# A change to a kernel

A Trainium2 kernel in raw Bass. Each change is traced through the code before it is run; then its result is given, and at the end why.

## The inputs

From the reference program:

~~~python
D_MODEL = 1024
BATCH = 1
SEQ = 1024
DEPTH = 1
N_FOX_HEADS = 8
FOX_HEAD_DIM = 64
FOX_WIDTH = N_FOX_HEADS * FOX_HEAD_DIM
N_DIFF_HEADS = 4
DIFF_QK_DIM = 64
DIFF_V_DIM = 2 * DIFF_QK_DIM
DIFF_QK_WIDTH = N_DIFF_HEADS * 2 * DIFF_QK_DIM
DIFF_WIDTH = N_DIFF_HEADS * DIFF_V_DIM
MIX_WIDTH = FOX_WIDTH + DIFF_WIDTH
IN_SIZES = (FOX_WIDTH, FOX_WIDTH, FOX_WIDTH, N_FOX_HEADS,
            DIFF_QK_WIDTH, DIFF_QK_WIDTH, DIFF_WIDTH)
IN_WIDTH = sum(IN_SIZES)
IN_SPLITS = tuple(int(v) for v in np.cumsum(IN_SIZES)[:-1])
ROPE_THETA = 500000.0
ROPE_DIM = DIFF_QK_DIM // 4
D_FF = 2816
FFN_RESIDUAL_WEIGHT = 0.5
Q_BLOCK = 128
RMS_EPS = 1e-6
DEPTH_2 = 2
CHUNK = 64
N_META = 16
EPS = 1e-6
N_EVEN = (DEPTH_2 + 1) // 2
N_ODD = DEPTH_2 // 2
CONV_W = 4
LRU_WIDTH = D_MODEL
LRU_BLOCKS = 4
LRU_BLOCK = LRU_WIDTH // LRU_BLOCKS
RG_LRU_C = 8.0
SSD_WIDTH = D_MODEL
SSD_HEAD_DIM = 64
SSD_HEADS = SSD_WIDTH // SSD_HEAD_DIM
SSD_GROUPS = 2
SSD_HPG = SSD_HEADS // SSD_GROUPS
def setup_inputs(seed=0):
    out = dict(first_inputs(seed))
    for name, value in second_inputs(seed + 1).items():
        if name != "x":
            out[name + "_2"] = value
    return out
def setup_inputs(seed=0):
    import zlib
    import numpy as np
    out = dict(_drawn_inputs(seed))
    spreads = {}
    factors = {'ffn1_post_g': 3.858,
     'mix_post_g': 3.456,
     'fox_forget_b': 8.0,
     'diff_lambda_q1': 8.0,
     'diff_subln_g': 4.391,
     'ffn2_pre_g': 5.502,
     'ffn2_post_g': 7.944,
     'lru_b_a_2': 8.0,
     'lru_b_x_2': 5.633,
     'ssd_d_2': 4.597,
     'ssd_norm_2': 2.852,
     'odd_norm_2': 3.24}
    for name, (base, spread) in spreads.items():
        noise = np.random.default_rng([zlib.crc32(name.encode()), seed]).standard_normal(out[name].shape)
        drawn = base * np.exp(spread * noise) if base else spread * noise
        out[name] = __import__('jax').numpy.asarray(drawn.astype(out[name].dtype))
    for name, factor in factors.items():
        out[name] = (out[name] * factor).astype(out[name].dtype)
    return out
~~~

## The kernel

This version passes the check below. Parts that the changes do not touch are left out, as marked.

~~~python
import itertools
import math
import concourse.bass as bass
from concourse import mybir
import numpy as np
D = 1024
T1 = 1024
META = 16
T2 = T1 + META
TK = 9 * 128
EPS = 1e-6
NEG = -1e30
# ... lines 13 to 19 left out
PASS = ("", "'", "''")
# ... lines 21 to 48 left out
UNIT_AT = {name: n for n, name in enumerate(UNITS)}
# ... lines 50 to 68 left out
    def up(self, key, by=1):
        self.n += by
        assert key not in self.vals
        self.vals[key] = self.n
        return self.h, by
# ... lines 74 to 78 left out
        self.freed, self.squares, self.steps = {}, {}, {}
# ... lines 80 to 84 left out
    def up(self, name, key, by=1):
        return self[name].up(key, by)
# ... lines 87 to 100 left out
        self.x, self.S, self.K = x, S, K
        self.seen, self.banks, self.held = {}, {}, {}
        self.nlate = self.nw = 0
    def wait_ge(self, name, key):
        sig = self.S[name]
        v = sig.val(key)
        if self.seen.get(name, 0) < v:
            self.seen[name] = v
            self.x.wait_ge(sig.h, v)
    def bank(self, b):
        for name, key in self.banks.get(b, ()):
            self.wait_ge(name, key)
class Buffers:
    def __init__(self, nc, ctx):
        self.nc = nc
        base = 16512
        at = self.at
# ... lines 118 to 139 left out
        f0 = o
        self.fxh, self.fxl = at("fxh", [8, T1], F32R, x0), at("fxl", [8, T1], F32R, x0 + 32768)
        self.rs1 = at("rs1", [512], F32, x0 + 65536)
        self.lam, self.lams = at("mlam", [256], F32, x0 + 65536), at("lams", [8], F32, f0 + 74752)
        self.acc = at("acc", [8, T1], F32, f0)
        self.fwh = [at(f"fwh{i}", [512], F32R, w0 + 4096 * i) for i in range(6)]
        self.fwl = [at(f"fwl{i}", [512], F32R, w0 + 4096 * i + 2048) for i in range(6)]
        f1 = f0 + 1024
# ... lines 148 to 155 left out
        self.fyh, self.fyl = at("fyh", [8, T1], F32, x0), at("fyl", [8, T1], F32, x0 + 32768)
# ... lines 157 to 185 left out
        self.lxin = [at("lxin0", [T2 + 8], F32, f0 + 33280), at("lxin1", [T2 + 8], F32, f0 + 70720)]
        self.lu = [at(f"lu{i}", [T2], F32, f0 + 37472 + 4160 * i) for i in range(2)]
        self.lb = [at(f"lb{i}", [T2], F32, f0 + 45792 + 4160 * i) for i in range(4)]
        self.lsm = at("lsm", [64], F32, f0 + 62432)
        self.lz = [at(f"lz{i}", [352], F32, f0 + 62688 + 1408 * i) for i in range(2)]
        self.lg = at("lg", [T2], F32, f0 + 66560)
        self.ldec, self.ltmp = at("ldec", [16], F32, f0 + 74784), at("ltmp", [64], F32, f0 + 74496)
# ... lines 193 to 199 stand in the diff
        self.sbc = at("sbc", [4, T2], F32, f0 + 36864)
        self.sbt = at("sbt", [9, 256], F32, f0 + 53504)
        self.sdt = at("sdt", [9, 16], F32, f0 + 62720)
        self.sxin = [at("sxin0", [T2 + 8], F32, f0 + 63296), at("sxin1", [T2 + 8], F32, r0)]
        self.scv = [at("scv0", [T2], F32, f0 + 67488), at("scv1", [T2], F32, r0 + 4192)]
        self.sz = [at(f"sz{i}", [352], F32, r0 + 8352 + 1408 * i) for i in range(2)]
# ... lines 206 to 270 left out
    def at(self, name, shape, dt, off):
        return self.nc.alloc_sbuf_tensor_at(name, [128] + shape, dt, offset=off)
# ... lines 273 to 275 left out
    def m(self, name):
        if name in MATS2:
            i = MATS2.index(name)
            return self.mat2[:, i * 128:(i + 1) * 128]
        i = MATS.index(name)
        return self.mat[:, i * 128:(i + 1) * 128]
    def bank(self, b, n=512, p0=0, p1=128):
        return self.ps[p0:p1, b * 512:b * 512 + n]
# ... lines 284 to 292 left out
    S, K = sp.S, sp.K
# ... lines 294 to 304 left out
def act_units(act, i):
    S, K = act.S, act.K
    while act.nw <= min(i, NUNITS - 1):
        n = act.nw
        act.wait_ge(f"ld_w{n % 2}", n)
        if n >= 3:
            act.wait_ge(*S.unit_free(n - 3))
        for name, key in ring_gates(S, n):
            act.wait_ge(name, key)
        act.x.activation(K.whi[n % 3][:, :], K.raw[n % 2][:, :], ACT.Copy).then_inc(*S.up("w_hi", n))
        act.nw += 1
def pool_units(pool, i):
    S, K = pool.S, pool.K
    while pool.nw <= min(i, NUNITS - 1):
        n = pool.nw
        pool.wait_ge("w_hi", n)
        pool.x.tensor_tensor(K.wlo[n % 3][:, :], K.raw[n % 2][:, :], K.whi[n % 3][:, :],
                             ALU.subtract).then_inc(*S.up("w_lo", n))
        pool.nw += 1
# ... lines 324 to 332 left out
def pe_product(pe, out, K, part, key, wait=None):
    S = pe.S
    for k in range(K):
        wh, wl, xh, xl = part(k)
        if wait is not None:
            wait(k)
        pe.x.matmul(out, wh, xh, start=k == 0, stop=False)
        pe.x.matmul(out, wl, xh, start=False, stop=False)
        last = pe.x.matmul(out, wh, xl, start=False, stop=k == K - 1)
        if k == K - 1:
            last.then_inc(*S.up("pe_group", key))
def eight(K, wh, wl, c0, c1):
    def part(k):
        o = k * 128
        return wh[:, o:o + 128], wl[:, o:o + 128], K.xh[:, k, c0:c1], K.xl[:, k, c0:c1]
    return part
def dve_rsqrt(dve, K, tag, st, p, n, dim, factor):
    S = dve.S
    R, V = K.t[2 + 2 * p][:, 0:n], K.t[5][:, 0:n]
# ... lines 352 to 355 left out
    dve.x.tensor_scalar(V, K.bank(2 + p, n), 1.0 / dim, EPS, ALU.mult, ALU.add).then_inc(*S.up("dve_var", (tag, st)))
    dve.wait_ge("act_rs", (tag, st))
    dve.x.tensor_tensor(V, R, V, ALU.mult).then_inc(*S.up("dve_rs", (tag, st, 0)))
    dve.wait_ge("dve_rs", (tag, st, 0))
    dve.x.scalar_tensor_tensor(V, V, -0.5 * factor, R, ALU.mult, ALU.mult).then_inc(*S.up("dve_rs", (tag, st, 1)))
    dve.wait_ge("dve_rs", (tag, st, 1))
    dve.x.scalar_tensor_tensor(R, V, 1.5 * factor, R, ALU.add, ALU.mult).then_inc(*S.up("dve_rs", (tag, st)))
class Late:
    def __init__(self, tag, c, pre, banks, dest, post=None, factor=1.0, ready=None, gates=(), xfree=(), back=None,
                 destfree=(), second=False, pairs=False):
        self.tag, self.c, self.pre, self.banks, self.dest = (tag, c), c, pre, banks, dest
        self.post, self.factor, self.ready, self.gates, self.xfree = post, factor, ready, gates, xfree
        self.back, self.destfree = back, destfree
        self.second, self.pairs = second, pairs
        self.head = not second
        if second:
            c0, c1 = self.cols = CHUNKS[c]
            self.acols = max(c0 - META, 0), c1 - META
        else:
            c0, c1 = self.acols = self.cols = HALVES[c]
# ... lines 376 to 382 left out
def mix_norms():
    return [Late("n2", c, "mix_pre_g", ((4, 5), (7, 3))[c], mixer_tiles, "ffn1_post_g", 0.5,
                 lambda k, c=c: acc_ready(1, k, c), [("pe_step", (1, STEP_AT["gate", 21, "M7"]))],
                 [("pe_step", (1, NSTEP - 1 if c else last_step("M7")))],
                 destfree=[("ft_lo", (1, NSTEP - 1))], pairs=True) for c in range(2)]
def out_norms():
    return [Late("n3", c, "ffn2_pre_g", (2 + c, (2, 4)[c]), side_tiles, "mix_post_g", 1.0,
                 lambda k, c=c: ("dve_out", (k, c)), [("pe_mix", ("mix", 95)), ("dve_mix", ("root", 7, 1))],
                 [("pe_group", ("out", 7, c))], "mix") for c in range(2)]
# ... lines 392 to 403 stand in the diff
    return V[:, 0:c1 - c0], R[:, 0:c1 - c0]
def rows_of(K, L, k):
    c0, c1 = L.cols
    return K.res[:, k, c0:c1] if L.second else K.res[:, k, META + c0:META + c1]
def high_of(K, L, k):
    c0, c1 = L.cols
    return (K.xh if L.second else K.fxh)[:, k, c0:c1]
def low_of(K, L, k):
    c0, c1 = L.cols
    return (K.xl if L.second else K.fxl)[:, k, c0:c1]
# ... lines 414 to 420 stand in the diff
    if L.post is None:
        e.wait_ge(f"ld_x{L.c}{k // 2}", 0)
    else:
        e.wait_ge("late_y", (L.tag, k))
def act_square(act, L, st, k):
    S, K = act.S, act.K
    q = act.nlate
    act.nlate += 1
    if st:
        rows_ready(act, L, k)
        src = rows_of(K, L, k)
    else:
        act.wait_ge(*L.ready(k))
        src = K.acc[:, k, L.acols[0]:L.acols[1]]
    n = L.cols[1] - L.cols[0] if st else L.acols[1] - L.acols[0]
# ... lines 436 to 444 stand in the diff
    q = pe.nlate
    pe.nlate += 1
    S.squares[L.tag, st, k] = q
    first = q
    if in_pair(L, st, k):
        if k % 2 == 0:
            return
        first = S.square_at((L.tag, st, k - 1))
        pe.wait_ge("late_add", q)
    b = L.banks[st]
    n = L.cols[1] - L.cols[0] if st else L.acols[1] - L.acols[0]
    pe.wait_ge("late_sq", q)
    begin = k == (1 if in_pair(L, st, k) else 0)
    if begin:
        pe.bank(b)
    pe.x.matmul(K.bank(b, n), K.m("ones"), square_tile(K, L, first)[:, 0:n], start=begin, stop=k == 7,
                skip_group_check=True).then_inc(*S.up("pe_late", q))
    S["pe_late"].vals[first] = S["pe_late"].n
    if k == 7:
        S["pe_late"].vals[(L.tag, st)] = S["pe_late"].n
        pe.banks[b] = [("late_root", (L.tag, st, "v"))]
def pool_pair(pool, L, k):
    S, K = pool.S, pool.K
    q, first = S.square_at((L.tag, 0, k)), S.square_at((L.tag, 0, k - 1))
    x = square_tile(K, L, first)[:, :]
    pool.wait_ge("late_sq", first)
    pool.wait_ge("late_sq", q)
    pool.x.tensor_tensor(x, x, square_tile(K, L, q)[:, :], ALU.add).then_inc(*S.up("late_add", q))
def dve_variance(dve, L, st):
    S, K = dve.S, dve.K
    V, R = norm_tiles(K, L, st)
# ... lines 476 to 483 stand in the diff
    if st and L.post is not None:
        act.wait_ge("late_y", (L.tag, 7))
    act.wait_ge("late_root", (L.tag, st, "v"))
    act.x.activation(R, V, ACT.Ln).then_inc(*S.up("late_rs", (L.tag, st, "ln")))
    act.wait_ge("late_rs", (L.tag, st, "ln"))
    act.x.activation(R, R, ACT.Exp, scale=-0.5).then_inc(*S.up("late_rs", (L.tag, st)))
def dve_root(dve, L, st):
    S, K = dve.S, dve.K
    V, R = norm_tiles(K, L, st)
    factor = 1.0 if st else L.factor
    dve.wait_ge("late_rs", (L.tag, st))
    dve.x.tensor_tensor(V, R, V, ALU.mult).then_inc(*S.up("late_root", (L.tag, st, 0)))
    dve.wait_ge("late_root", (L.tag, st, 0))
    dve.x.scalar_tensor_tensor(V, V, -0.5 * factor, R, ALU.mult, ALU.mult).then_inc(*S.up("late_root", (L.tag, st, 1)))
    dve.wait_ge("late_root", (L.tag, st, 1))
    if st == 0:
        dve.x.scalar_tensor_tensor(R, V, 1.5 * factor, R, ALU.add, ALU.mult).then_inc(*S.up("late_root", (L.tag, 0, "r")))
        return
    for g in L.destfree:
        dve.wait_ge(*g)
    pieces = L.dest(K, L.c)
    for i, (tile, o, n) in enumerate(pieces):
        key = (L.tag, 1, "r") if i == len(pieces) - 1 else (L.tag, 1, "r", i)
        dve.x.scalar_tensor_tensor(tile[:, 0:n], V[:, o:o + n], 1.5, R[:, o:o + n], ALU.add,
                                   ALU.mult).then_inc(*S.up("late_root", key))
def dve_apply(dve, L, k):
    S, K = dve.S, dve.K
    c0, c1 = L.acols
    f, y = K.acc[:, k, c0:c1], K.res[:, k, META + c0:META + c1]
    dve.wait_ge("late_root", (L.tag, 0, "r"))
    dve.x.scalar_tensor_tensor(f, f, K.v(L.post, k), norm_tiles(K, L, 0)[1], ALU.mult,
                               ALU.mult).then_inc(*S.up("late_a", (L.tag, k)))
    if L.back:
        dve.wait_ge(f"back{k}", L.back)
    dve.wait_ge("late_a", (L.tag, k))
    dve.x.tensor_tensor(y, y, f, ALU.add).then_inc(*S.up("late_y", (L.tag, k)))
def act_high(act, L, k):
    S, K = act.S, act.K
    rows_ready(act, L, k)
    for g in L.xfree:
        act.wait_ge(*g)
    act.x.activation(high_of(K, L, k), rows_of(K, L, k), ACT.Copy,
                     scale=K.v(L.pre, k)).then_inc(*S.up("late_hi", (L.tag, k)))
def dve_low(dve, L, k):
    S, K = dve.S, dve.K
    dve.wait_ge("late_hi", (L.tag, k))
    dve.x.scalar_tensor_tensor(low_of(K, L, k), rows_of(K, L, k), K.v(L.pre, k), high_of(K, L, k), ALU.mult,
                               ALU.subtract).then_inc(*S.up("late_lo", (L.tag, k)))
# ... lines 532 to 538 stand in the diff
    for L in norms:
        e.wait_ge("late_lo", (L.tag, 7))
        e.wait_ge("late_hi", (L.tag, 7))
        e.wait_ge("late_root", (L.tag, 1, "r"))
        e.wait_ge("pe_late", (L.tag, 1))
STD = 2
ORDER = ("M1", "M5", "M6", "M3", "M7", "M2", "M4")
KT = 11
# ... lines 547 to 561 left out
STEPS = _ffn_steps()
STEP_AT = {s: n for n, s in enumerate(STEPS)}
NSTEP = len(STEPS)
FIRST_GATE = 4 * STD
FIRST_DOWN = FIRST_GATE + 7 * (22 - STD)
def _down_loads(table):
    at, count = {}, 0
    for n in range(FIRST_DOWN, NSTEP):
        at[n] = list(range(count, count + len(table[STEPS[n][1]])))
# ... lines 571 to 575 left out
def last_step(m):
    return STEP_AT["down", m, KT - 1]
def ring(K, n):
# ... lines 579 to 583 left out
def row_slot(K, i):
    return K.frow[i % 8]
def down_raw(K, n):
    _, m, k = STEPS[n]
    return K.fsum[k] if m in ("M5", "M6") else raw_slot(K, RAW_AT[n][0])
def down_row(K, n):
# ... lines 590 to 596 stand in the diff
    e.wait_ge(f"ld_fr{i // 4 % 2}{i % 4}", (f, "down", i))
def row_landed(e, f, i):
    e.wait_ge(f"ld_fh{i % 8}", (f, i))
def same(step, m):
    return STEP_AT[step[:2] + (m,)]
def raw_sum(e, f, n):
    S, K, step = e.S, e.K, STEPS[n]
# ... lines 604 to 609 left out
    if m == "M6":
        e.wait_ge("fw_lo", (f, same(step, "M5")))
    elif m == "M3":
        e.wait_ge("fw_lo", (f, same(step, "M1")))
        e.wait_ge("dve_fsum", (f, same(step, "M6")))
    elif m == "M7":
        e.wait_ge("fw_lo", (f, same(step, "M6")))
# ... lines 617 to 619 left out
def dve_down_sum(dve, f, n):
    if not FIRST_DOWN <= n < NSTEP or STEPS[n][1] not in RAW_SUMS:
        return
    S, K = dve.S, dve.K
    _, m, k = STEPS[n]
    total, at = K.fsum[k], RAW_AT[n]
# ... lines 626 to 628 left out
    if m == "M5":
        dve.wait_ge("pe_step", (f, STEP_AT["gate", 21, "M4"]))
        out, x, y, op = total, first, raw_slot(K, at[1]), ALU.add
    elif m == "M6":
        dve.wait_ge("fw_lo", (f, STEP_AT["down", "M5", k]))
        out, x, y, op = total, total, first, ALU.subtract
    else:
        dve.wait_ge("dve_fsum", (f, STEP_AT["down", "M6", k]))
        out, x, y, op = first, first, total, ALU.subtract
    dve.x.tensor_tensor(out, x, y, op).then_inc(*S.up("dve_fsum", (f, n)))
def act_operand(act, f, n):
    if n >= NSTEP:
        return
    S, K, step = act.S, act.K, STEPS[n]
# ... lines 643 to 645 left out
        last = UNIT_AT["OUT.7'"]
# ... lines 647 to 655 left out
    act.x.activation(ring(K, n)[0], raw, ACT.Copy).then_inc(*S.up("fw_hi", (f, n)))
def pool_operand(pool, f, n):
    if n >= NSTEP:
        return
    S, K, step = pool.S, pool.K, STEPS[n]
# ... lines 661 to 663 left out
    pool.x.tensor_tensor(lo, raw, hi, ALU.subtract).then_inc(*S.up("fw_lo", (f, n)))
def act_row(act, f, n):
    if not FIRST_DOWN <= n < NSTEP:
        return
    S, K = act.S, act.K
    act.wait_ge(*S.step_free(f, n - 4 if n >= FIRST_DOWN + 4 else STEP_AT["gate", 21, "M1"]))
    row_landed(act, f, ROW_AT[n][0])
    act.x.activation(row_ring(K, n)[0], down_row(K, n), ACT.Copy).then_inc(*S.up("ft_hi", (f, n)))
def dve_row_low(dve, f, n):
    if not FIRST_DOWN <= n < NSTEP:
        return
# ... lines 675 to 680 stand in the diff
        hi, lo, _ = mixed(K, m, i)
        return hi, lo
    k, (c0, c1) = {"M1": (i, HALVES[1]), "M3": (4 + i, HALVES[0]), "M2": (4 + i, HALVES[1])}[m]
    return K.fxh[:, k, c0:c1], K.fxl[:, k, c0:c1]
def mixed(K, m, i):
    if m == "M4":
# ... lines 687 to 697 left out
def pe_ffn(pe, f, norms, after):
    S, K = pe.S, pe.K
    def operand(n):
        pe.wait_ge("fw_lo", (f, n))
        return ring(K, n)
    def std(j):
        at = 4 * j
        def part(first, c0, c1):
            def of(k):
                wh, wl = operand(at + first + k // 4)
# ... lines 708 to 710 left out
        for c, (c0, c1) in enumerate(HALVES):
# ... lines 712 to 727 left out
    def gate(n):
        _, j, m = STEPS[n]
        b = pair_bank(j % 2, m)
        wh, wl = operand(n)
# ... lines 732 to 740 left out
        last.then_inc(*S.up("pe_step", (f, n)))
        S.steps[f, n] = "pe_step", (f, n)
        sem, what = GATE_READ[m]
        pe.banks[b] = [(sem, (f, j, what))]
    def down(n):
        _, m, k = STEPS[n]
        end = k == KT - 1
        wh, wl = operand(n)
        pe.wait_ge("ft_lo", (f, n))
# ... lines 750 to 763 left out
        S.steps[f, n] = "pe_step", (f, n)
# ... lines 765 to 774 left out
def act_mix(act, f, m, part, pre):
    S, K = act.S, act.K
    def scaled(out, src, i, key):
        act.x.activation(out, src, ACT.Copy, scale=K.v(pre, i)).then_inc(*S.up("act_mix", key))
    for i in range(4):
# ... lines 780 to 785 left out
        else:
            act.wait_ge("dve_mixsum", (f, m, i))
            act.x.activation(hi, t, ACT.Copy, scale=1.0 if m == "M4" else -1.0).then_inc(*S.up("act_mix", (f, m, i)))
def act_ffn(act, f, norms, after):
    S, K = act.S, act.K
# ... lines 791 to 794 left out
    def copied(j, m, what, tile, free):
        for name, key in free:
            act.wait_ge(name, key)
        act.wait_ge("pe_step", (f, STEP_AT["gate", j, m]))
        act.x.activation(tile, K.bank(pair_bank(j % 2, m)), ACT.Copy).then_inc(*S.up("act_fe", (f, j, what)))
# ... lines 800 to 840 left out
    for n in range(FIRST_GATE + 3, NSTEP):
        act_operand(act, f, n + 4)
        before = STEPS[n - 1]
        if before[0] == "gate" and n > FIRST_GATE + 3:
            beside(before[1], before[2])
# ... lines 846 to 851 stand in the diff
def dve_scaled(dve, f, j, c, norms):
    S, K = dve.S, dve.K
    tile = (K.rs0, K.rs1)[c][:, :]
    b = 2 * ((2 * j + c) % 2)
    u = 4 * (j % 2) + 2 * c
    dve.wait_ge("late_root", (norms[c].tag, 1, "r"))
# ... lines 858 to 861 left out
def dve_mix(dve, f, m, part, pre):
    S, K = dve.S, dve.K
    for i in range(4):
# ... lines 865 to 886 left out
        else:
            if m == "M6":
                dve.wait_ge("dve_mixsum", (f, "M7", i))
                dve.wait_ge("dve_mixsum", (f, "M4", i))
            ins = dve.x.scalar_tensor_tensor(lo, t, -1.0, hi, ALU.mult, ALU.subtract)
        ins.then_inc(*S.up("dve_mixlo", (f, m, i)))
def dve_ffn(dve, f, norms, after):
    S, K = dve.S, dve.K
# ... lines 895 to 906 left out
    def read(j, m, out, other, op, what):
        dve.wait_ge("pe_step", (f, STEP_AT["gate", j, m]))
# ... lines 909 to 912 left out
    def difference(j, out, x, y, *need):
        for what in need:
            dve.wait_ge("dve_fe", (f, j) + (what if isinstance(what, tuple) else (what,)))
        dve.x.tensor_tensor(out, x, y, ALU.subtract).then_inc(*S.up("dve_fe", (f, j, "D")))
# ... lines 917 to 960 left out
    def total(m, p):
        k, c = OUT_OF[m][0] + p, OUT_OF[m][1]
        acc, bank = K.acc[:, k, 512 * c:512 * c + 512], K.bank(down_bank(m, p))
# ... lines 964 to 989 left out
    for n in range(FIRST_GATE, NSTEP):
        before = STEPS[n - 1]
# ... lines 992 to 1010 left out
def acc_ready(f, k, c):
    return "dve_acc", (f, (("M3", "M2"), ("M7", "M4"))[k // 4][c], k % 4)
def pool_mix(pool, f):
    S, K = pool.S, pool.K
# ... lines 1015 to 1020 left out
    for L in norms:
# ... lines 1022 to 1035 left out
    S, K = e.S, e.K
    c0, c1 = HALVES[c]
    e.x.dma_start(K.res[:, k:k + 2, META + c0:META + c1], A["x"][:, k:k + 2, c0:c1]).then_inc(*S.up(f"ld_x{c}{k // 2}", 0, 16))
def sp_ffn(sp, A, f):
    S, K = sp.S, sp.K
# ... lines 1041 to 1067 left out
    def store(j):
# ... lines 1069 to 1076 left out
        first, second, third = (1, 3, 0) if j < STD else (1, 0, 3)
# ... lines 1078 to 1147 left out
def act_in(act, norms):
    S, K = act.S, act.K
# ... lines 1150 to 1160 left out
    act.wait_ge("dve_lru", "e1")
# ... lines 1162 to 1176 left out
def dve_constants(dve):
    S, K = dve.S, dve.K
    dve.wait_ge("ld_mat", 0)
    dve.wait_ge("ld_masks", 0)
    for n, (out, src) in enumerate(((K.idb, K.m("ident")), (K.cmb, K.t[0][:, 0:128]), (K.smb, K.t[0][:, 128:256]))):
        dve.x.tensor_copy(out[:, :], src).then_inc(*S.up("dve_const", n))
# ... lines 1183 to 1192 left out
def dve_in(dve, norms):
    decay = Decay(dve)
    dve.wait_ge("ld_vec", 0)
    for L in norms:
# ... lines 1197 to 1213 left out
class IntoMixerPE:
    def __init__(self, pe, norms):
        self.pe, self.norms = pe, norms
    def begin(self):
        pass
    def beside(self, ft):
        for k in {2: range(4), 4: range(4, 8)}.get(ft, ()):
            pe_square(self.pe, self.norms[0], 0, k)
    def end(self):
        for k in range(8):
            pe_square(self.pe, self.norms[1], 0, k)
class IntoMixerAct:
    def __init__(self, act, norms):
# ... lines 1227 to 1232 stand in the diff
            act_square(act, a, 0, k)
        if ft == 6:
            act_root(act, a, 0)
        if ft >= 7:
            act_high(act, a, ft - 7)
    def end(self):
# ... lines 1239 to 1256 left out
class IntoMixerDve:
    def __init__(self, dve, norms):
        self.dve, self.norms = dve, norms
# ... lines 1260 to 1270 left out
    def end(self):
# ... lines 1272 to 1292 left out
class IntoMixerPool:
    def __init__(self, pool, norms):
        self.pool, self.norms = pool, norms
# ... lines 1296 to 1300 left out
    def end(self):
        pool_units(self.pool, UNIT_AT["IN.24"])
        for k in (1, 3, 5):
            pool_pair(self.pool, self.norms[1], k)
        pool_units(self.pool, UNIT_AT["IN.24"] + 2)
class IntoEvenPE:
    def __init__(self, pe, norms):
        self.pe, self.norms = pe, norms
# ... lines 1309 to 1355 stand in the diff
        self.dve, self.norms = dve, norms
# ... lines 1357 to 1404 stand in the diff
        dve_root(dve, d, 1)
class IntoEvenPool:
    def __init__(self, pool, norms):
        self.pool, self.norms = pool, norms
# ... lines 1409 to 1415 stand in the diff
        pool.wait_ge("fw_lo", (2, NSTEP - 1))
        for ti in range(2):
            pool.x.memset(K.lxin[ti][:, 0:3], 0.0).then_inc(*pool.S.up("pool_lru", ("zero", ti)))
OUT_SUMS = [[(0, 0, k) for k in range(4)],
            [(0, 0, k) for k in range(4, 8)] + [(1, 0, 0)],
# ... lines 1421 to 1428 left out
    for c, st, k in OUT_SUMS[f]:
# ... lines 1430 to 1433 left out
    for c, st, k in OUT_SUMS[f]:
# ... lines 1435 to 1495 left out
def _mixer_places():
    out, prev, waiting = [], None, None
    ring = itertools.count()
# ... lines 1499 to 1625 left out
def pe_mixer(pe, norms, after):
    S, K = pe.S, pe.K
    PS = K.ps
    def gate(c):
        c0, c1 = HALVES[c]
        i, wh, wl = pe_unit(pe, "IN.24")
# ... lines 1632 to 1634 left out
        pe.banks[c] = [("dve_mix", ("z8", c))]
        S.freed[i] = "pe_group", ("gate", c)
    def project(t):
        for w, (which, u) in enumerate(MIX_PROJ):
            i, wh, wl = pe_unit(pe, mixer_unit(t, u))
# ... lines 1640 to 1655 left out
    def rows():
        c0, c1 = HALVES[0]
        for f in range(8):
            i, wh, wl = pe_unit(pe, f"OUT.{f}")
# ... lines 1660 to 1673 left out
    def top(t, qb, h, r, beside=None):
# ... lines 1675 to 1696 left out
        if h == qb // 4:
            for i in range(2):
                e = (b + i) * 512 + s1 - s0
                last = pe.x.matmul(PS[:, e - 128:e], K.idb[:, :], K.cmb[:, :], start=False, stop=False,
                                   skip_group_check=True)
            last.then_inc(*S.up("pe_mix", ("max", t, qb, h)))
        pe.banks[b] = pe.banks[b + 1] = [("dve_mix", ("max", t, qb, h))]
# ... lines 1704 to 1730 left out
        pe.banks[b] = pe.banks[b + 1] = [("act_mix", ("p", n))]
# ... lines 1732 to 1735 left out
        pe.banks[5] = [("dve_mix", ("spread", t, c))]
# ... lines 1737 to 1761 left out
            last = pe.x.matmul(PS[64 * i:64 * i + 64, 2560:3072], K.m("ones")[:, 0:64], sum_tile(K, t, c)[:, i, :])
        last.then_inc(*S.up("pe_mix", ("total", t, c)))
        pe.banks[5] = [("dve_mix", ("rec", t, c))]
# ... lines 1765 to 1772 left out
        pe.banks[b] = [("act_prj", ("flip", t, c))]
# ... lines 1774 to 1779 left out
        c0, c1 = HALVES[c]
# ... lines 1781 to 1802 left out
        last = pe.x.matmul(PS[:, 8 * b:8 * b + 8], K.mnc[0:8, 128 * b:128 * b + 128], K.mat[0:8, 0:8])
    last.then_inc(*S.up("pe_mix", "ct"))
    pe.banks[0] = [("dve_mix", "ct")]
    scores = None
    for at, (what, arg, r) in enumerate(MIXER):
# ... lines 1808 to 1834 left out
    c0, c1 = HALVES[1]
    for f in range(8):
        i, wh, wl = pe_unit(pe, f"OUT.{f}'")
# ... lines 1838 to 1841 left out
        pe.banks[b] = [("dve_out", (f, 1))]
        S.freed[i] = "pe_group", ("out", f, 1)
        pe_out_step(pe, after, f)
    pe_out_end(pe, after)
def act_mixer(act, norms, after):
    S, K = act.S, act.K
# ... lines 1848 to 1897 left out
        c0, c1 = HALVES[c]
# ... lines 1899 to 1910 left out
        c0, c1 = HALVES[c]
        act.wait_ge("dve_mix", ("sum", t, c))
        act.x.activation(K.mb[:, 0, :], K.ot[:, t, c0:c1], ACT.Square).then_inc(*S.up("act_mix", ("square", t, c)))
    def var(t, c, r):
        R, V = K.mb[:, 0, :], K.mb[:, 1, :]
# ... lines 1916 to 1920 left out
        (c0, c1), (k0, k1) = HALVES[c], PARTS[p]
# ... lines 1922 to 1968 left out
def dve_mixer(dve, norms, after):
    S, K = dve.S, dve.K
# ... lines 1971 to 1977 left out
    dve.x.tensor_scalar(K.mones[:, :], K.m("ones"), -1.0, None, ALU.mult).then_inc(*S.up("dve_mix", "ones"))
    for c, (c0, c1) in enumerate(HALVES):
# ... lines 1980 to 2009 left out
        c0, c1 = HALVES[0]
# ... lines 2011 to 2041 left out
        c0, c1 = HALVES[c]
# ... lines 2043 to 2053 left out
        c0, c1 = HALVES[c]
# ... lines 2055 to 2064 left out
        c0, c1 = HALVES[c]
# ... lines 2066 to 2078 left out
    def root(t, c):
        c0, c1 = HALVES[c]
        o = K.ot[:, t, c0:c1]
        R, V = K.mb[:, 0, :], K.mb[:, 1, :]
# ... lines 2083 to 2132 left out
    c0, c1 = HALVES[1]
# ... lines 2134 to 2139 left out
    S, K = pool.S, pool.K
    pool.wait_ge("ld_meta", 0)
    for c, (c0, c1) in enumerate(((0, META + 512), (META + 512, T2))):
# ... lines 2143 to 2183 left out
        c0, c1 = HALVES[c]
# ... lines 2185 to 2193 left out
        (c0, c1), (k0, k1) = HALVES[c], PARTS[p]
# ... lines 2195 to 2230 left out
def even_places(e, first, conv_in, conv, out_rows, gate, recur, z_unit, finish=lambda g, tj: None):
# ... lines 2232 to 2256 left out
FIRST_BANK = {"E.0": (0, 1, 2), "E.1": (3, 4, 3), "E.8": (6, 5, 7)}
# ... lines 2258 to 2265 left out
def pe_unit3(pe, name, banks, freed):
    S, K = pe.S, pe.K
    i, wh, wl = pe_unit(pe, name)
    for c, (c0, c1) in enumerate(CHUNKS):
# ... lines 2270 to 2272 left out
        pe.banks[b] = [freed(c)]
    S.freed[i] = "pe_group", (name, 2)
def gate_free(g, tj):
    if tj:
        return [("dve_conv", (2 * g, 3))]
    return [("dve_lru", ("gate", g - 1, 0))] if g else []
def pe_even(pe, norms):
    S, K = pe.S, pe.K
# ... lines 2281 to 2299 stand in the diff
        tile = 2 * g + ti
        pe_unit3(pe, f"E.{tile}", conv_banks(ti), lambda c: ("dve_lru", ("xin", tile, c)))
    def gate(g, tj):
        pe_unit3(pe, f"E.{8 + 2 * g + tj}", gate_banks(g, tj), lambda c: ("dve_lru", ("silu", g, tj, c)))
    def recur(g, tj):
# ... lines 2305 to 2320 left out
    def out_rows(g, hh):
        i, wh, wl = pe_unit(pe, f"EO.{g}.{hh}")
# ... lines 2323 to 2333 left out
        S.freed[i] = "pe_group", ("EO", g, 4 * hh + 3, 2)
# ... lines 2335 to 2337 left out
def act_even(act, norms):
    S, K = act.S, act.K
# ... lines 2340 to 2342 left out
    def sigmoid(g, tj, c):
        c0, c1 = CHUNKS[c]
        act.wait_ge("dve_lru", ("gs", g, tj, c))
# ... lines 2346 to 2360 left out
    def conv(g, ti):
# ... lines 2362 to 2365 left out
        act.x.activation(K.uh[:, ti, :], K.lu[ti][:, :], ACT.Copy).then_inc(*S.up("act_lru", ("uh", g, ti)))
# ... lines 2367 to 2370 left out
    def recur(g, tj):
        tile = 2 * g + tj
        act_units(act, UNIT_AT[f"L.{g}"] + 1)
        for which, dst, bname in ((0, R_, "lru_b_a_2"), (1, I_, "lru_b_x_2")):
            if (g, tj) != (0, 0):
                pg, pt = (g, 0) if tj else (g - 1, 1)
                act.wait_ge("dve_lru", ("ir" if which == 0 else "scan", pg, pt))
# ... lines 2378 to 2409 left out
        for c, (c0, c1) in enumerate(CHUNKS):
# ... lines 2411 to 2417 left out
def dve_conv_rows(dve, tile, c):
    S, K = dve.S, dve.K
    c0, c1 = CHUNKS[c]
    x, out = K.lxin[tile], K.lu[tile][:, c0:c1]
    def key(k):
        return (tile, k) if c == 2 else (tile, k, c)
    dve.wait_ge("dve_lru", ("xin", tile, c))
    dve.x.tensor_scalar(out, x[:, c0:c1], K.v("lru_conv_w_2", tile), K.v("lru_conv_b_2", tile), ALU.mult,
                        ALU.add).then_inc(*S.up("dve_conv", key(0)))
    for k in range(1, 4):
        dve.wait_ge("dve_conv", key(k - 1))
        dve.x.scalar_tensor_tensor(out, x[:, c0 + k:c1 + k], K.v("lru_conv_w_2", 8 * k + tile), out, ALU.mult,
                                   ALU.add).then_inc(*S.up("dve_conv", key(k)))
def dve_conv4(dve, out, x, wname, nw, bname, tile, key, steps=range(4)):
    S, K = dve.S, dve.K
# ... lines 2433 to 2440 left out
class Decay:
    def __init__(self, dve):
        self.dve, self.S, self.n = dve, dve.S, 0
        K = dve.K
        self.L, self.E1, self.Z, self.Z2 = [K.ltmp[:, 8 * i:8 * i + 8] for i in range(4)]
# ... lines 2446 to 2452 left out
        dve, step, S, L, E1 = self.dve, self.step, self.S, self.L, self.E1
        step(dve.x.tensor_scalar(L, self.lam, -1.0, None, ALU.mult))
        dve.x.tensor_tensor(E1, L, self.lam, ALU.min).then_inc(*S.up("dve_lru", "e1"))
# ... lines 2456 to 2463 left out
    def end(self):
        dve, step, S, L, Z, Z2, AC = self.dve, self.step, self.S, self.L, self.Z, self.Z2, self.AC
# ... lines 2466 to 2471 left out
        dve.x.tensor_scalar(self.N8, AC, -1.0, None, ALU.mult).then_inc(*S.up("dve_lru", "n8"))
def dve_xin(dve, g, ti, c, b):
    S, K = dve.S, dve.K
    tile = 2 * g + ti
    c0, c1 = CHUNKS[c]
    dve.wait_ge("pe_group", (f"E.{tile}", c))
    if g:
        dve.wait_ge("dve_conv", (tile - 2, 3))
        if ti == 0:
            dve.wait_ge("dve_lru", ("gate", g - 1, 1))
    dve.x.tensor_tensor(K.lxin[ti][:, 3 + c0:3 + c1], K.bank(b, c1 - c0), K.lr[c][:, 0:c1 - c0],
                        ALU.mult).then_inc(*S.up("dve_lru", ("xin", tile, c)))
def dve_gate(dve, g, tj, c):
    S, K = dve.S, dve.K
    c0, c1 = CHUNKS[c]
    for free in gate_free(g, tj):
        dve.wait_ge(*free)
    dve.wait_ge("pe_group", (f"E.{8 + 2 * g + tj}", c))
    dve.x.tensor_tensor(gate_tile(K, tj)[:, c0:c1], K.bank(gate_banks(g, tj)[c], c1 - c0), K.lr[c][:, 0:c1 - c0],
                        ALU.mult).then_inc(*S.up("dve_lru", ("gs", g, tj, c)))
def dve_first_root(dve, c):
    dve.wait_ge("late_root", (("n4", c), 1, "r"))
    dve.wait_ge("fw_lo", (2, NSTEP - 1))
    dve.wait_ge("pool_lru", ("zero", 1))
def dve_first(dve, c):
    dve_first_root(dve, c)
    for ti in range(2):
        dve_xin(dve, 0, ti, c, FIRST_BANK[f"E.{ti}"][c])
    dve_gate(dve, 0, 0, c)
def dve_even(dve, norms):
    S, K = dve.S, dve.K
# ... lines 2503 to 2506 left out
        c0, c1 = CHUNKS[c]
# ... lines 2508 to 2525 left out
    def conv(g, ti, steps=range(4)):
# ... lines 2527 to 2529 left out
                dve.wait_ge("dve_lru", ("xin", tile, c))
# ... lines 2531 to 2548 left out
        dve.x.tensor_scalar(L_, L_, 1e-18, None, ALU.max).then_inc(*S.up("dve_lru", ("clip", g, tj)))
# ... lines 2550 to 2645 left out
def pe_flip(pe, k, parts=range(3)):
    S, K = pe.S, pe.K
    PS = K.ps
    src = K.scv[k % 2] if k < 8 else None
# ... lines 2650 to 2966 left out
def act_scan(act):
# ... lines 2968 to 2999 left out
    def turn(c):
# ... lines 3001 to 3003 left out
        for half in range(2):
            b = 6 + half
            src = r3(PS[:, b * 512:b * 512 + 512], 4)[:, :, 0:n]
# ... lines 3007 to 3136 left out
def _eb_order():
    head = [(f, c) for c in range(3) for f in range(3)]
# ... lines 3139 to 3160 left out
def pe_even_out(pe):
# ... lines 3162 to 3171 left out
    def paced(c):
        def wait(k):
# ... lines 3174 to 3177 left out
    for f, c in EB_ORDER:
        c0, c1, w = columns(c)
        i, wh, wl = pe_unit(pe, f"EB.{f}")
        part = eight(K, wh, wl, c0, c1)
        wait = paced(c) if f == 0 else None
# ... lines 3183 to 3194 left out
def pe_odd_sum(pe, c, k):
# ... lines 3196 to 3200 left out
    pe.x.matmul(K.bank(b, columns(c)[2]), K.m("ones"), odd_square(K, c, k), start=k == 0, stop=k == 7,
                skip_group_check=True).then_inc(*S.up("pe_odd_sum", (c, k)))
# ... lines 3203 to 3489 left out
def pe_odd(pe):
    S, K = pe.S, pe.K
    PS = K.ps
    for c, (c0, c1) in enumerate(CHUNKS):
        for k in range(3):
            i, wh, wl = pe_unit(pe, f"Q.{24 + k}")
# ... lines 3496 to 3506 left out
    def project(t):
        for which, w in ODD_PROJ:
            i, wh, wl = pe_unit(pe, f"Q.{8 * w + t}")
# ... lines 3510 to 3534 left out
    def rows():
        c0, c1 = CHUNKS[0]
        for f in range(8):
            i, wh, wl = pe_unit(pe, f"QO.{f}")
# ... lines 3539 to 3586 left out
    def sums(it):
# ... lines 3588 to 3637 left out
def act_odd(act):
# ... lines 3639 to 3701 left out
    def sums(it):
# ... lines 3703 to 3730 left out
def dve_odd(dve):
# ... lines 3732 to 3787 left out
    def sums(it):
# ... lines 3789 to 3926 left out
def pe_final(pe):
    S, K = pe.S, pe.K
    for what, arg in LAST:
        if what == "row":
# ... lines 3931 to 3933 left out
            i, wh, wl = pe_unit(pe, f"QO.{f}{PASS[c]}")
# ... lines 3935 to 3939 left out
        elif what == "square":
# ... lines 3941 to 3947 left out
            pe.x.matmul(K.bank(b, c1 - c0), K.m("ones"), last_square(K, ci, k, c1 - c0), start=k == 0, stop=k == 7,
                        skip_group_check=True).then_inc(*S.up("pe_stat", (("last", ci), 0) if k == 7 else q))
# ... lines 3950 to 3952 left out
def act_final(act):
    S, K = act.S, act.K
    odd_end(act)
    for what, arg in LAST:
# ... lines 3957 to 3969 left out
        elif what == "root":
            c0, c1 = CUTS[arg]
            R = K.t[2 + 2 * (arg % 2)][:, 0:c1 - c0]
# ... lines 3973 to 3977 left out
def dve_final(dve):
    S, K = dve.S, dve.K
    odd_end(dve)
    for what, arg in LAST:
# ... lines 3982 to 3988 left out
        elif what == "apply":
# ... lines 3990 to 3992 left out
            R = K.t[2 + 2 * (ci % 2)][:, 0:c1 - c0]
# ... lines 3994 to 4213 left out
~~~

## The check

Each version is built for the chip and then run in the instruction-level simulator with its race detector on. The run must end, and the outputs must be finite and agree with the reference within bounds. A version can fail by a data race, a semaphore race, a deadlock, NaN or inf, wrong values, a read of memory that it has not written, or a refusal by the build. The simulator fills memory that was never written with NaN and refuses most reads of bytes that still belong to an earlier tile. The race detector takes semaphore waits and drains, with what follows from them, as order. Queue order serves between TensorE's matmuls and transposes, except in the row-tile case below; on another engine it does not order a compute instruction's write after an earlier compute instruction's read, whatever the distance. It also counts as data races, when nothing orders them, two engines on one PSUM bank and 32-partition quadrant, reads included; two matmuls from different row tiles of one tiling mode into one bank and quadrant; and two Pool instructions in which different Q7 cores both read or both write the same 16 partitions, the cores being counted from each operand's start partition. A wait on an engine's compute instruction covers its earlier compute instructions. Most reads of SBUF or PSUM bytes last written under another tensor's name are refused, padding included.

## Change 1, to the kernel above

~~~diff
--- before.py
+++ after.py
@@ -193,7 +193,11 @@
         self.lzs = [at(f"lzs{i}", [352], F32, f0 + 1408 * i) for i in range(6)]
         self.lr = [self.rs0] + self.lz
         self.sr = [self.rs0, at("sr1", [352], F32, f0 + 71648), at("sr2", [352], F32, f0 + 73056)]
-        self.lq = [at(f"lq{i}", [352], F32, f0 + o) for i, o in enumerate((45792, 47200, 60800))]
+        self.frl = at("frl", [512], F32R, f1 + 36864)
+        self.la = [self.fyh[:, 4 + i, 512:864] for i in range(4)] + [self.fyl[:, 4 + i, 640:992] for i in range(4)]
+        self.la.append(self.fyl[:, 3, 640:992])
+        self.lq = [at(f"lq{i}", [352], F32, f0 + o)
+                   for i, o in enumerate([39936 + 1408 * i for i in range(7)] + [55648, 60800])]
         self.lv = [self.t[5], at("lv1", [352], F32, f0 + 50016), at("lv2", [352], F32, f0 + 51424)]
         self.ly = [self.t[4], at("ly1", [352], F32, f0 + 52832), at("ly2", [352], F32, f0 + 54240)]
         self.sx = at("sx", [9, 1024], F32, f0)
@@ -392,12 +396,68 @@
 def even_tiles(K, c):
     return [(K.lr[c], 0, CHUNKS[c][1] - CHUNKS[c][0])]
 def even_norms():
-    return [Late("n4", c, "even_norm_2", ((0, 1, 2)[c], (5, 7, 0)[c]), even_tiles, "ffn2_post_g", 0.5,
-                 lambda k, c=c: acc_ready(2, k, min(c, 1)), [("fw_lo", (2, NSTEP - 1)), ("ft_lo", (2, NSTEP - 1))],
-                 [("pe_step", (2, NSTEP - 1))], destfree=[("ft_lo", (2, NSTEP - 1))], second=True) for c in range(3)]
+    end = ("pe_step", (2, NSTEP - 1))
+    return [Late("n4", c, "even_norm_2", ((4, 7, 2)[c], (5, 7, 0)[c]), even_tiles, "ffn2_post_g", 0.5,
+                 lambda k, c=c: acc_ready(2, k, min(c, 1)),
+                 xfree=([("pe_step", (2, last_step("M7")))], [end, ("pe_late", (("n4", 2), 0, 0))], [end])[c],
+                 destfree=[("ft_lo", (2, NSTEP - 1))], second=True) for c in range(3)]
+def _square_places():
+    g = range(9, 18)
+    order = [((0, 0, k), k) for k in range(8)]
+    order += [((0, 1, k), (*g[0:7], 8)[k]) for k in range(8)]
+    order += [((1, 0, k), k) for k in range(4)] + [((2, 0, k), 4 + k) for k in range(4)]
+    order += [((1, 0, 4 + k), g[k]) for k in range(4)] + [((2, 0, 4 + k), g[4 + k]) for k in range(4)]
+    order += [((c, 1, k), g[4 + (4 + 8 * (c - 1) + k) % 5]) for c in (1, 2) for k in range(8)]
+    out, used = {}, {}
+    for (c, st, k), tile in order:
+        out[c, st, k] = tile, used.get(tile)
+        used[tile] = (("n4", c), st, k // 4)
+    return out
+SQUARE_AT = _square_places()
+def act_quarter(act, L, st, k):
+    S, K = act.S, act.K
+    tile, before = SQUARE_AT[L.c, st, k]
+    if st:
+        rows_ready(act, L, k)
+        src = rows_of(K, L, k)
+    else:
+        act.wait_ge(*L.ready(k))
+        src = K.acc[:, k, L.acols[0]:L.acols[1]]
+    if before is not None:
+        act.wait_ge("pe_late", before)
+    act.x.activation(quarter_tile(K, L, st, k), src, ACT.Square).then_inc(*S.up("late_sq", (L.tag, st, k)))
+def quarter_tile(K, L, st, k):
+    n = norm_tiles(K, L, st)[0].shape[1]
+    tile = SQUARE_AT[L.c, st, k][0]
+    return (K.la + K.lq)[tile][:, 0:n]
+def pe_quarters(pe, L, st, half):
+    S, K = pe.S, pe.K
+    b = L.banks[st]
+    n = norm_tiles(K, L, st)[0].shape[1]
+    if half == 0:
+        pe.bank(b)
+    for j in range(4):
+        pe.wait_ge("late_sq", (L.tag, st, 4 * half + j))
+    for j in range(4):
+        last = pe.x.matmul(K.bank(b, n, 32 * j, 32 * j + 32), K.m("ones")[:, 0:32], quarter_tile(K, L, st, 4 * half + j),
+                           start=half == 0, stop=half == 1, skip_group_check=True)
+    last.then_inc(*S.up("pe_late", (L.tag, st, half)))
+    if half:
+        pe.banks[b] = [("late_rs", (L.tag, st, "sums"))]
+def act_quarters(act, L, st):
+    S, K = act.S, act.K
+    V = norm_tiles(K, L, st)[0]
+    act.wait_ge("pe_late", (L.tag, st, 1))
+    act.x.activation(V, K.bank(L.banks[st], V.shape[1]), ACT.Copy).then_inc(*S.up("late_rs", (L.tag, st, "sums")))
+def pe_joined(pe, L, st):
+    S, K = pe.S, pe.K
+    V, b = norm_tiles(K, L, st)[0], L.banks[st]
+    pe.wait_ge("late_rs", (L.tag, st, "sums"))
+    pe.x.matmul(K.bank(b, V.shape[1]), K.m("ones"), V).then_inc(*S.up("pe_late", (L.tag, st)))
+    pe.banks[b] = [("late_root", (L.tag, st, "v"))]
 def norm_tiles(K, L, st):
     c0, c1 = L.cols if st else L.acols
-    if L.head:
+    if L.head or (L.c, st) == (0, 0):
         V, R = K.nt[2 * L.c], K.nt[2 * L.c + 1]
     else:
         V, R = (K.lv[L.c], K.ly[L.c]) if L.second else (K.t[5 + 2 * L.c], K.t[4 + 2 * L.c])
@@ -414,7 +474,7 @@
 def square_tile(K, L, q):
     if L.head:
         return K.sq[q % 4]
-    return K.lq[q % 3] if L.second else K.t[8 + q % 4]
+    return K.t[8 + q % 4]
 def in_pair(L, st, k):
     return L.pairs and st == 0 and k < 6
 def rows_ready(e, L, k):
@@ -436,9 +496,8 @@
     if k == 0:
         for g in L.gates:
             act.wait_ge(*g)
-    ring = 3 if L.second else 4
-    if q >= ring:
-        act.wait_ge("pe_late", q - ring)
+    if q >= 4:
+        act.wait_ge("pe_late", q - 4)
     act.x.activation(square_tile(K, L, q)[:, 0:n], src, ACT.Square).then_inc(*S.up("late_sq", q))
 def pe_square(pe, L, st, k):
     S, K = pe.S, pe.K
@@ -476,8 +535,8 @@
     dve.wait_ge("pe_late", (L.tag, st))
     if st and L.post is not None:
         dve.wait_ge("late_root", (L.tag, 0, "r"))
-    dve.x.tensor_scalar(V, K.bank(L.banks[st], V.shape[1]), 1.0 / D, EPS, ALU.mult,
-                        ALU.add).then_inc(*S.up("late_root", (L.tag, st, "v")))
+    dve.x.tensor_scalar(V, K.bank(L.banks[st], V.shape[1]), 1.0 / (32 * D if L.second else D), EPS,
+                        ALU.mult, ALU.add).then_inc(*S.up("late_root", (L.tag, st, "v")))
 def act_root(act, L, st):
     S, K = act.S, act.K
     V, R = norm_tiles(K, L, st)
@@ -532,7 +591,10 @@
 def pe_paced(pe, L, st):
     def wait(k):
         pe.wait_ge("late_lo", (L.tag, k))
-        if st and k:
+        if st and L.second:
+            if k == 4:
+                pe_quarters(pe, L, 1, 0)
+        elif st and k:
             pe_square(pe, L, 1, k - 1)
     return wait
 def late_done(e, norms):
@@ -590,7 +652,7 @@
     return row_slot(K, ROW_AT[n][0])
 def row_ring(K, n):
     s = (n - FIRST_DOWN) % 4
-    return K.fxh[:, s, 512:1024], K.fxl[:, s, 512:1024]
+    return K.fxh[:, s, 512:1024], K.frl[:, :] if s == 3 else K.fxl[:, s, 512:1024]
 def raw_landed(e, f, step, q):
     e.wait_ge(f"ld_fr{step[1] % 2}{q}", (f, "gate", step[1], 0))
 def slot_landed(e, f, i):
@@ -675,6 +737,8 @@
     S, K = dve.S, dve.K
     hi, lo = row_ring(K, n)
     dve.wait_ge("ft_hi", (f, n))
+    if n == FIRST_DOWN + 3:
+        dve.wait_ge("pe_step", (f, STEP_AT["gate", 21, "M7"]))
     dve.x.tensor_tensor(lo, down_row(K, n), hi, ALU.subtract).then_inc(*S.up("ft_lo", (f, n)))
 def gate_rows(K, m, i):
     if m in ("M5", "M6", "M7", "M4"):
@@ -846,6 +910,8 @@
         act_row(act, f, n + 3)
         if n == FIRST_DOWN:
             after.begin()
+        if STEPS[n][1] == "M2":
+            after.ahead(STEPS[n][2])
         if STEPS[n][1] == "M4":
             after.beside(STEPS[n][2])
     after.end()
@@ -1227,6 +1293,8 @@
         self.act, self.norms = act, norms
     def begin(self):
         exp_ln(self.act)
+    def ahead(self, ft):
+        pass
     def beside(self, ft):
         act, (a, b) = self.act, self.norms
         for k in {0: range(4), 3: range(4, 8)}.get(ft, ()):
@@ -1309,47 +1377,77 @@
     def begin(self):
         pass
     def beside(self, ft):
-        pass
+        pe, a = self.pe, self.norms[0]
+        if ft == 0:
+            pe_quarters(pe, a, 0, 0)
+            pe_quarters(pe, a, 0, 1)
+        elif ft == 1:
+            pe_joined(pe, a, 0)
+        elif ft == 8:
+            pe_quarters(pe, a, 1, 0)
+        elif ft == 9:
+            pe_quarters(pe, a, 1, 1)
     def end(self):
-        for L in self.norms[0:2]:
-            for k in range(8):
-                pe_square(self.pe, L, 0, k)
+        pe, (a, b, d) = self.pe, self.norms
+        pe_joined(pe, a, 1)
+        pe_quarters(pe, b, 0, 0)
+        pe_quarters(pe, d, 0, 0)
 class IntoEvenAct:
     def __init__(self, act, norms):
         self.act, self.norms = act, norms
     def begin(self):
         exp_ln(self.act)
+    def ahead(self, ft):
+        act, a = self.act, self.norms[0]
+        if ft == 1:
+            act.wait_ge("pe_step", (2, STEP_AT["gate", 21, "M4"]))
+        for k in {1: (0, 1), 2: (2, 3), 4: (4, 5), 5: (6, 7)}.get(ft, ()):
+            act_quarter(act, a, 0, k)
     def beside(self, ft):
-        pass
+        act, (a, b, d) = self.act, self.norms
+        if ft == 1:
+            act_quarters(act, a, 0)
+        elif ft == 2:
+            act_root(act, a, 0)
+        elif 4 <= ft < 8:
+            for k in (2 * ft - 8, 2 * ft - 7):
+                act_high(act, a, k)
+                act_quarter(act, a, 1, k)
+        elif ft == 8:
+            for L in (b, d):
+                for k in range(4):
+                    act_quarter(act, L, 0, k)
+            act_units(act, UNIT_AT["E.0"])
+        elif ft == 9:
+            act_units(act, UNIT_AT["E.1"])
     def end(self):
         act, (a, b, d) = self.act, self.norms
-        for k in range(8):
-            act_square(act, a, 0, k)
-        act_units(act, UNIT_AT["E.0"])
-        act_root(act, a, 0)
-        for k in range(8):
-            act_square(act, b, 0, k)
-        act_units(act, UNIT_AT["E.1"])
-        for k in range(8):
-            act_high(act, a, k)
-            act_square(act, a, 1, k)
-            if k == 3:
-                act_root(act, b, 0)
+        act.wait_ge("fw_lo", (2, NSTEP - 1))
+        act.wait_ge("ft_lo", (2, NSTEP - 1))
+        act_quarters(act, a, 1)
+        for k in range(4, 8):
+            act_quarter(act, b, 0, k)
         act_units(act, UNIT_AT["E.8"])
-        for k in range(8):
-            act_square(act, d, 0, k)
+        act_quarters(act, b, 0)
+        act_root(act, a, 1)
+        act_root(act, b, 0)
+        for k in range(4, 8):
+            act_quarter(act, d, 0, k)
         for k in range(8):
             act_high(act, b, k)
-            act_square(act, b, 1, k)
+            act_quarter(act, b, 1, k)
             if k == 3:
-                act_root(act, a, 1)
+                act_quarters(act, d, 0)
             if k == 5:
                 act_root(act, d, 0)
         for k in range(8):
             act_high(act, d, k)
-            act_square(act, d, 1, k)
+            act_quarter(act, d, 1, k)
             if k == 3:
+                act_quarters(act, b, 1)
+            if k == 5:
                 act_root(act, b, 1)
+        act_quarters(act, d, 1)
         act_root(act, d, 1)
 class IntoEvenDve:
     def __init__(self, dve, norms):
@@ -1357,48 +1455,47 @@
     def begin(self):
         pass
     def beside(self, ft):
-        pass
+        dve, a = self.dve, self.norms[0]
+        if ft == 2:
+            dve_variance(dve, a, 0)
+        elif ft == 3:
+            dve_root(dve, a, 0)
+        elif 4 <= ft < 8:
+            for k in (2 * ft - 8, 2 * ft - 7):
+                dve_apply(dve, a, k)
+                if k:
+                    dve_low(dve, a, k - 1)
+        elif ft == 8:
+            dve_low(dve, a, 7)
     def end(self):
         dve, (a, b, d) = self.dve, self.norms
-        dve_variance(dve, a, 0)
-        dve_root(dve, a, 0)
-        for k in range(8):
-            dve_apply(dve, a, k)
-            if k:
-                dve_low(dve, a, k - 1)
-            if k == 3:
-                dve_variance(dve, b, 0)
-            if k == 5:
-                dve_root(dve, b, 0)
-        dve_low(dve, a, 7)
+        dve_variance(dve, a, 1)
+        dve_variance(dve, b, 0)
+        dve_root(dve, a, 1)
+        dve_root(dve, b, 0)
         for k in range(8):
             dve_apply(dve, b, k)
             if k:
                 dve_low(dve, b, k - 1)
-            if k == 2:
-                dve_variance(dve, a, 1)
-            if k == 4:
-                dve_root(dve, a, 1)
             if k == 5:
                 dve_variance(dve, d, 0)
             if k == 7:
                 dve_root(dve, d, 0)
         dve_low(dve, b, 7)
+        for k in range(8):
+            dve_apply(dve, d, k)
+            if k:
+                dve_low(dve, d, k - 1)
+            if k == 5:
+                dve_variance(dve, b, 1)
+        dve_low(dve, d, 7)
         K = dve.K
         dve.wait_ge("dve_lru", "n8")
         dve.x.tensor_copy(K.lsm[:, 32:48], K.ldec[:, :]).then_inc(*dve.S.up("dve_lru", "decay"))
         dve_first(dve, 0)
-        for k in range(8):
-            dve_apply(dve, d, k)
-            if k:
-                dve_low(dve, d, k - 1)
-            if k == 2:
-                dve_variance(dve, b, 1)
-            if k in (1, 3):
-                dve_conv_rows(dve, k // 2, 0)
-            if k == 4:
-                dve_root(dve, b, 1)
-        dve_low(dve, d, 7)
+        dve_root(dve, b, 1)
+        for ti in range(2):
+            dve_conv_rows(dve, ti, 0)
         dve_first(dve, 1)
         dve_conv_rows(dve, 0, 1)
         dve_variance(dve, d, 1)
@@ -1409,7 +1506,8 @@
     def begin(self):
         pass
     def beside(self, ft):
-        pass
+        if ft in (8, 9):
+            pool_units(self.pool, UNIT_AT["E.0"] + ft - 8)
     def end(self):
         pool, K = self.pool, self.pool.K
         pool_units(pool, UNIT_AT["E.8"])
@@ -2281,19 +2379,29 @@
     def first():
         freed = {"E.0": lambda c: ("dve_lru", ("xin", 0, c)), "E.1": lambda c: ("dve_lru", ("xin", 1, c)),
                  "E.8": lambda c: ("dve_lru", ("silu", 0, 0, c))}
+        a, b, d = norms
+        def head(k):
+            pe.wait_ge("late_lo", (a.tag, 7))
+            if k == 3:
+                pe_quarters(pe, b, 0, 1)
+            if k == 5:
+                pe_joined(pe, b, 0)
         for c, (c0, c1) in enumerate(CHUNKS):
             for name in FIRST:
                 i, wh, wl = pe_unit(pe, name)
-                b = FIRST_BANK[name][c]
-                pe.bank(b)
-                pe_product(pe, K.bank(b, c1 - c0), 8, eight(K, wh, wl, c0, c1), (name, c),
-                           pe_paced(pe, norms[c], name == "E.0"))
-                pe.banks[b] = [freed[name](c)]
-                if name == "E.0":
-                    pe_square(pe, norms[c], 1, 7)
-                    if c == 0:
-                        for k in range(8):
-                            pe_square(pe, norms[2], 0, k)
+                bank = FIRST_BANK[name][c]
+                pe.bank(bank)
+                wait = None if name != "E.0" else pe_paced(pe, norms[c], 1) if c else head
+                pe_product(pe, K.bank(bank, c1 - c0), 8, eight(K, wh, wl, c0, c1), (name, c), wait)
+                pe.banks[bank] = [freed[name](c)]
+                if c and name == "E.0":
+                    pe_quarters(pe, norms[c], 1, 1)
+                if c and name == "E.1":
+                    pe_joined(pe, norms[c], 1)
+                if (c, name) == (0, "E.1"):
+                    pe_quarters(pe, d, 0, 1)
+                if (c, name) == (0, "E.8"):
+                    pe_joined(pe, d, 0)
                 if c == 2:
                     S.freed[i] = "pe_group", (name, 2)
     def conv_in(g, ti):
~~~

### Trace

1. The hunks in order.
- Buffers: adds `frl` at f0+37888 (2048 bytes). Adds nine `la` views of `fyh`/`fyl`. Grows `lq` to nine tiles: seven from f0+39936 in steps of 1408, then 55648 and 60800.
- `even_norms`: banks become (4,5), (7,7), (2,0). Gates are dropped and `xfree` is per chunk.
- New code: `SQUARE_AT`, `act_quarter`, `quarter_tile`, `pe_quarters`, `act_quarters`, `pe_joined`. `norm_tiles` sends (0,0) to `nt`.
- `square_tile` and `act_square` lose the ring of three. `dve_variance` divides by 32·D for second norms.
- `pe_paced` calls quarters at k == 4. `row_ring` slot 3 low becomes `frl`, and `dve_row_low` gets one wait.
- `ahead` hook: called at M2 steps.
- IntoEvenPE, Act, Dve and Pool: chunk 0 moves into M4 steps. On DVE the whole third-chunk apply loop moves before `dve_first(dve, 0)`.
- `first()`: a `head` wait, and new places for quarters and joins.

2. Arithmetic of the quarters. Matmul j writes partitions 32j to 32j+32 with `ones[:, 0:32]`, start on half 0, stop on half 1. Quadrant j holds the column sums of squares j and 4+j, repeated on 32 rows. `pe_joined` sums 128 rows, so each total is counted 32 times. The line `1.0 / (32 * D if L.second else D)` undoes that. A start flag clears only the bank on the written quadrants, as the Trainium skill's PSUM page says, so four starts in one bank leave each other alone.

3. Legality of operands. The outputs start at 0/32/64/96 and have 32 columns of weights; all contract over 128 rows, so they are one row tile. ACT copies fp32 PSUM to SBUF. Indices: `(*g[0:7], 8)` has eight entries; `g[4 + ...%5]` tops out at g[8] = 17, and `la + lq` has 18 tiles. These fit.

4. Do `la` squares collide with the row ring? `fyh[:, 4+i, 512:864]` is in rows 4 to 7, while the ring uses rows 0 to 3 of `fxh`. `la[8]` is `fyl[:, 3, 640:992]`, inside old ring slot 3 low, which `frl` replaces. ACT waits `pe_step` of gate 21 M4 in `ahead(1)` before the first write, so gate readers are done. What lies at f0+37888 to 49792 during the feed-forward is in lines left out.

5. Do the conv rows now overlap `lq`? `lu1` begins at f0+41632, and its chunk 0 reaches 43040, over lq1 and lq2 (tiles 10, 11). Their last use is (1,0,5) and (1,0,6), read by `pe_quarters(pe, b, 0, 1)`. DVE has passed `dve_variance(dve, b, 0)`, which waits for the later join on PE. Ordered.

6. V reuse for b: `act_quarters(act, b, 1)` overwrites lv1. ACT has earlier waited `late_y` of (b, 7) through `rows_ready`, and DVE's root of stage 0 precedes that. No race.

7. Chunk 0 chain inside M4: ACT squares in M2, PE `beside(0)` halves, ACT `beside(1)` copy, PE `beside(1)` join, DVE `beside(2)` variance, ACT `beside(2)` root, DVE `beside(3)`. Each waits only on something earlier. Which bank M2's totals leave free, and when, is left out. Then `act_high(a,k)` needs `late_y`, and `dve_low(a,k-1)` follows apply k; this advances.

8. End part, chunk b. ACT's `act_quarter(b,1,k)` uses g index 4+(4+k)%5, giving g8, g4, g5, g6, g7, g8, g4, g5. At k = 5 it waits on pe_late (b,1,0), produced in E.0 chunk 1 at k == 4. PE needs `late_lo` (b,4), which DVE issues after apply 5 and before `dve_variance(dve, d, 0)`. Bank 7 was left with `late_root` (b,0,v), already issued. This works. The d join before it needs `act_quarters(act, d, 0)` at ACT k == 3, also earlier.

9. Chunk d on ACT. Index is 4+(12+k)%5: k=0 gives g6, k=1 g7, k=2 g8, k=3 g4, k=4 g5, k=5 g6 again. So `SQUARE_AT[2,1,5]` has before = (("n4",2),1,0), and `act.wait_ge("pe_late", before)` at k = 5 needs half 0 of d stage 1. Trips 0 to 4 need at most (b,1,1), made after E.0 chunk 1; that closes.

10. When can PE issue half 0 of d stage 1? In E.0 at c = 2, `pe_paced` at k == 4 calls `pe_quarters(pe, L, 1, 0)`. Half 0 runs `pe.bank(b)` with b = banks[1] = 0. Bank 0 was written by E.0 at c = 0, which set `pe.banks[bank] = [freed[name](c)]`, namely ("dve_lru", ("xin", 0, 0)). No later write in `first()` touches bank 0 before this. So PE waits for xin (0,0).

11. Who makes xin (0,0)? Only `dve_xin` in `dve_first(dve, 0)`. In the new DVE `end` that call stands after `for k in range(8): dve_apply(dve, d, k)` with its lows and `dve_low(dve, d, 7)`. Low (d,6) waits `late_hi` (d,6), and low (d,7) waits (d,7). ACT issues `act_high(act, d, 6)` only after `act_quarter(act, d, 1, 5)`. The old order had `dve_first(dve, 0)` before the d loop; that supply has moved behind the thing it feeds.

12. Is there an escape? The counter pe_late is raised by PE in order; ACT's needed value is that of (d,1,0), and PE stands before it. The cycle: ACT quarter (d,1,5) → PE half 0 in bank 0 → DVE xin (0,0) → DVE low (d,6) → ACT high (d,6) → behind ACT quarter (d,1,5). ACT, PE and DVE queues run in program order, so every schedule reaches it.

13. Remaining places. `dve_variance(dve, b, 1)` at DVE k == 5 needs the join after E.1 c = 1 and the ACT copy at k == 3; both precede the block. E.8 c = 1 in bank 5 waits for (a,1,v), done. Pool's units at ft 8 and 9 follow ACT's `w_hi` in the same order.

14. Weighing: the arithmetic and the visible overlaps hold. Unseen buffer placements leave some race risk, but the wait cycle on bank 0 and tile g6 is certain. The forecast is a deadlock in the hand-over to the even layer.

Verdict before the run: it deadlocks (chance of passing: 4 in 100).

### Result

The version deadlocked.

~~~text
DeadlockException: Deadlock detected!
simulate(): machine quiescent with 18 timeline(s) still parked — deadlock:
  core 0 I-10913: parked on SemWait { wait: SyncWait { sync_type: semaphore, id: 127, ant_name: Some("dve_lru"), wait_mode: sem_ge_imm, wait_value: Some(27), wait_reg: None }, receive_overhead_ns: 12 }
  core 0 I-25431: parked on SemWait { wait: SyncWait { sync_type: semaphore, id: 105, ant_name: Some("pe_late"), wait_mode: sem_ge_imm, wait_value: Some(90), wait_reg: None }, receive_overhead_ns: 8 }
  core 0 I-31980: parked on SemWait { wait: SyncWait { sync_type: semaphore, id: 165, ant_name: Some("late_hi"), wait_mode: sem_ge_imm, wait_value: Some(71), wait_reg: None }, receive_overhead_ns: 7 }
[cut]
~~~

## Trying a fix

Steps 9 to 12 found it: `dve_lru` 27 is PE's bank-0 wait, `pe_late` 90 is ACT's g6 wait, `late_hi` 71 is DVE's low (d,6). The message is cut. `dve_first(dve, 0)` must precede the d loop; E.1's later bank-3 wait profits too.

~~~diff
--- before.py
+++ after.py
@@ -1483,4 +1483,8 @@
                 dve_root(dve, d, 0)
         dve_low(dve, b, 7)
+        K = dve.K
+        dve.wait_ge("dve_lru", "n8")
+        dve.x.tensor_copy(K.lsm[:, 32:48], K.ldec[:, :]).then_inc(*dve.S.up("dve_lru", "decay"))
+        dve_first(dve, 0)
         for k in range(8):
             dve_apply(dve, d, k)
@@ -1490,8 +1494,4 @@
                 dve_variance(dve, b, 1)
         dve_low(dve, d, 7)
-        K = dve.K
-        dve.wait_ge("dve_lru", "n8")
-        dve.x.tensor_copy(K.lsm[:, 32:48], K.ldec[:, :]).then_inc(*dve.S.up("dve_lru", "decay"))
-        dve_first(dve, 0)
         dve_root(dve, b, 1)
         for ti in range(2):
~~~

By the time DVE has passed `dve_variance(dve, d, 0)`, PE has finished all three chunk-0 products, so the moved `dve_first(dve, 0)` needs nothing from the d loop. Bank 0 is then free for half 0 of d, and ACT's quarter (d,1,5) can proceed. The counts stay in program order, and `lxin0` ends below the `lq` tiles. The remaining risk is a race or stale bytes in left-out placements that the deadlock hid; passing is likely. Chance of passing: 77 in 100.

The patched version passed the check.

The pass confirms that the early `dve_first(dve, 0)` breaks the ring, with no race in the simulator; the patched version was not run on a chip. It cures the fault by restoring that call's old place. It gives up only having chunk d's loop queued ahead of these reads. The try's "must precede the d loop" is stricter than this ring asks: the call has only to stand before the low of (d,6), the first DVE work that waits on ACT's blocked queue. The try states 27, 90 and 71 as facts; tying them to those instructions rests partly on left-out lines.

## Why change 1 failed

The deciding rule comes from the code: each queue stops at its own unmet wait, so a read that frees a bank may not stand behind work that waits, directly or through other queues, for the bank's next write or for anything queued behind that write. In the kernel before the change, `dve_first(dve, 0)` preceded the d loop. A chip would hang on the same unsatisfiable waits (not run); the Trainium skill's page on debugging hangs names these as a usual cause.

The trace in hindsight. The forecast was right. Steps 9 to 12 decided it: the tile recurrence, bank 0's reader, the moved supplier and the closed ring.

Step 8 leaves out that `act_quarter` of (b, 1, 1) also waits, on (d, 0, 1) through g[4]; PE issues that after E.1 of chunk 0 without needing ACT's b loop, so this wait is met. Step 7 rests on the unprinted order of `_ffn_steps`, and step 4 leaves the bytes under `lq` open. The passing run of the patched version showed no fault at either place, and the race risk kept in step 14 did not show.

To carry over. When a change moves a read that frees a PSUM bank behind other work in its queue, find the write that takes this bank next, and check whether that work waits, directly or through other queues, for this write or for anything queued behind it. Here the path ran through ACT's tile reuse wait.
